# A change to a kernel

A Trainium2 kernel in Tile for eight cores. Each change is traced through the code before it is run; then its result is given, and at the end why.

## The inputs

From the reference program:

~~~python
D_MODEL = 4096
BATCH = 1
SEQ = 512
DEPTH = 1
N_MEM = 256
D_MIX = D_MODEL
HEAD_DIM = 128
ATT_WIDTH = D_MIX // 2
ATT_HEADS = ATT_WIDTH // HEAD_DIM
ATT_KV_HEADS = 4
KV_WIDTH = ATT_KV_HEADS * HEAD_DIM
WINDOW = 128
BLOCK = 128
ROPE_THETA = 500000.0
ROT_DIM = HEAD_DIM // 4
LRU_WIDTH = D_MIX // 4
LRU_BLOCKS = 8
LRU_BLOCK_DIM = LRU_WIDTH // LRU_BLOCKS
CONV_WIDTH = 4
CONV_PAD = (2, 1)
LRU_C = 8.0
MEM_HEADS = 4
MEM_WIDTH = D_MIX // 4
MEM_HEAD_DIM = MEM_WIDTH // MEM_HEADS
EPS = 1e-6
SPLIT_WIDTHS = [ATT_WIDTH, KV_WIDTH, KV_WIDTH, LRU_WIDTH, MEM_WIDTH, ATT_WIDTH, LRU_WIDTH, MEM_WIDTH]
IN_WIDTH = sum(SPLIT_WIDTHS)
kernel_name = "hymba_bidir_swa_rglru_memxattn"
_drawn_inputs = setup_float32
def setup_float32(seed: int = 0) -> dict:
    key = jax.random.key(0)
    ks = jax.random.split(key, 20)
    f32 = jnp.float32
    nrm = lambda k, shape, scale: jax.random.normal(k, shape, f32) * scale
    gain = lambda k, shape: 1.0 + 0.1 * jax.random.normal(k, shape, f32)
    u = jax.random.uniform(ks[11], (DEPTH, 2, LRU_WIDTH), f32, 0.9, 0.999)
    a0 = jnp.power(u, 1.0 / LRU_C)
    lam = jnp.log(a0) - jnp.log1p(-a0)
    return {
        "x": nrm(ks[0], (BATCH, SEQ, D_MODEL), 1.0),
        "mem": nrm(ks[1], (BATCH, N_MEM, D_MODEL), 1.0),
        "pre_norm_gain": gain(ks[2], (DEPTH, D_MODEL)),
        "w_in": nrm(ks[3], (DEPTH, D_MODEL, IN_WIDTH), D_MODEL ** -0.5),
        "att_sink": nrm(ks[4], (DEPTH, ATT_HEADS), 0.5),
        "conv_w": nrm(ks[5], (DEPTH, CONV_WIDTH, LRU_WIDTH), CONV_WIDTH ** -0.5),
        "conv_b": nrm(ks[6], (DEPTH, LRU_WIDTH), 0.02),
        "lru_w_a": nrm(ks[7], (DEPTH, 2, LRU_BLOCKS, LRU_BLOCK_DIM, LRU_BLOCK_DIM), LRU_BLOCK_DIM ** -0.5),
        "lru_b_a": nrm(ks[8], (DEPTH, 2, LRU_WIDTH), 0.02),
        "lru_w_x": nrm(ks[9], (DEPTH, 2, LRU_BLOCKS, LRU_BLOCK_DIM, LRU_BLOCK_DIM), LRU_BLOCK_DIM ** -0.5),
        "lru_b_x": nrm(ks[10], (DEPTH, 2, LRU_WIDTH), 0.02),
        "lru_lambda": lam,
        "mem_norm_gain": gain(ks[12], (DEPTH, D_MODEL)),
        "w_mem_kv": nrm(ks[13], (DEPTH, D_MODEL, 2 * MEM_WIDTH), D_MODEL ** -0.5),
        "att_out_gain": gain(ks[14], (DEPTH, ATT_WIDTH)),
        "lru_out_gain": gain(ks[15], (DEPTH, LRU_WIDTH)),
        "mem_out_gain": gain(ks[16], (DEPTH, MEM_WIDTH)),
        "w_out": nrm(ks[17], (DEPTH, D_MIX, D_MODEL), D_MIX ** -0.5),
        "post_norm_gain": gain(ks[18], (DEPTH, D_MODEL)),
    }
def setup_float32(seed=0):
    import zlib
    import numpy as np
    out = dict(_drawn_inputs(seed))
    spreads = {}
    factors = {'att_sink': 8.0, 'lru_b_a': 38.373, 'lru_b_x': 23.35}
    for name, (base, spread) in spreads.items():
        noise = np.random.default_rng([zlib.crc32(name.encode()), seed]).standard_normal(out[name].shape)
        drawn = base * np.exp(spread * noise) if base else spread * noise
        out[name] = __import__('jax').numpy.asarray(drawn.astype(out[name].dtype))
    for name, factor in factors.items():
        out[name] = (out[name] * factor).astype(out[name].dtype)
    return out
def setup_inputs():
    return {k: jnp.asarray(v).astype(jnp.bfloat16) for k, v in setup_float32(0).items()}
~~~

## The kernel

This version passes the check below.

~~~python
import numpy as np
from concourse import mybir, bass
AX = ("core_a", "core_b", "hbm")
ACT = mybir.ActivationFunctionType
OP = mybir.AluOpType
AXL = mybir.AxisListType
RING = 11
def input_shard_spec():
    return {
        "x": (None, None, AX),
        "mem": (None, None, AX),
        "pre_norm_gain": (None, AX),
        "mem_norm_gain": (None, AX),
        "att_sink": (None, AX),
        "conv_w": (None, None, AX),
        "conv_b": (None, AX),
        "lru_w_a": (None, None, AX, None, None),
        "lru_b_a": (None, None, AX),
        "lru_w_x": (None, None, AX, None, None),
        "lru_b_x": (None, None, AX),
        "lru_lambda": (None, None, AX),
        "att_out_gain": (None, AX),
        "lru_out_gain": (None, AX),
        "mem_out_gain": (None, AX),
        "w_out": (None, None, AX),
        "post_norm_gain": (None, AX),
    }
def _rope_tables():
    half = 16
    inv = np.power(np.float32(500000.0), -np.arange(half, dtype=np.float32) * 2.0 / 32)
    ang = np.arange(512, dtype=np.float32)[None, :] * inv[:, None]
    c, s = np.cos(ang), np.sin(ang)
    t = np.zeros((32, 2, 512), np.float32)
    t[:16, 0], t[16:, 0] = c, c
    t[:16, 1], t[16:, 1] = -s, s
    return t
def kernel(tc, ins, outs):
    nc = tc.nc
    bf = mybir.dt.bfloat16
    f32 = mybir.dt.float32
    out = outs[0]
    G8 = [list(range(8))]
    EPS = 1e-6
    pid = nc.partition_id()
    pair = (pid // 2) * 2
    w_in, w_kv, w_out = ins["w_in"], ins["w_mem_kv"], ins["w_out"]
    V, S, P, T = nc.vector, nc.scalar, nc.gpsimd, nc.tensor
    rope_d = nc.inline_tensor(_rope_tables(), name="rope_tab")
    E = mybir.EngineType
    SYNC = mybir.DependencyInfo(mybir.DependencyClass.Sync, mybir.DependencyReason.DATA)
    chain = []
    def paced(ins, depth):
        if len(chain) >= depth:
            tc.add_manual_dep(ins.ins, chain[-depth].ins.name, SYNC, reason="paced loads")
        chain.append(ins)
        return ins
    with (tc.sbuf_pool(name="sb", bufs=1) as sb, tc.psum_pool(name="pa", bufs=5) as pa, tc.psum_pool(name="pm", bufs=3) as pm,
          tc.manual_schedule(engines={E.PE, E.DVE, E.Activation, E.Pool, E.SP})):
        def acc():
            return pa.tile([128, 512], f32, name="acc", tag="acc")
        def mis(shape, dt=f32):
            return pm.tile(shape, dt, name="mis", tag="mis")
        def b2(shape, name):
            return sb.tile(shape, bf, name=name, tag="b2", bufs=5)
        def s4(shape, name):
            return sb.tile(shape, f32, name=name, tag="s4", bufs=5)
        def ring(shape, name):
            return sb.tile(shape, bf, name=name, tag="wring", bufs=RING)
        def wsrc(w, j, off, ncol):
            v = w[0, :, bass.ds(off, ncol)]
            return v.rearrange("(r j p) n -> j p r n", j=4, p=128)[j]
        def load256(w, name, j, off, depth=3):
            t = ring([128, 8, 256], f"{name}{j}")
            paced(nc.sync.dma_start(out=t[:], in_=wsrc(w, j, off, 256)), depth)
            return t
        def load128(tiles, name, j, off, depth=3):
            if j % 2 == 0:
                tiles.append(ring([128, 2, 8, 128], f"{name}{j}"))
            paced(nc.sync.dma_start(out=tiles[-1][:, j % 2], in_=wsrc(w_in, j, off, 128)), depth)
        gv = sb.tile([8, 128], bf, name="gv")
        S.dma_start(out=gv[0:4, :], in_=ins["pre_norm_gain"][0].rearrange("(a n) -> a n", n=128))
        S.dma_start(out=gv[4:8, :], in_=ins["mem_norm_gain"][0].rearrange("(a n) -> a n", n=128))
        xs = sb.tile([128, 4, 512], bf, name="xs")
        xsrc = ins["x"][0].rearrange("(r p) n -> p r n", p=128)
        for a in range(2):
            nc.sync.dma_start(out=xs[:, :, a * 256:(a + 1) * 256], in_=xsrc[:, :, a * 256:(a + 1) * 256])
        ms = b2([128, 2, 512], "ms")
        S.dma_start(out=ms[:], in_=ins["mem"][0].rearrange("(r p) n -> p r n", p=128))
        ident = sb.tile([128, 128], bf, name="ident")
        P.memset(ident[:], 0.0)
        P.affine_select(out=ident[:], in_=ident[:], compare_op=OP.not_equal, fill=1.0, base=0, pattern=[[-1, 128]], channel_multiplier=1)
        onesf = sb.tile([128, 128], f32, name="onesf")
        V.memset(onesf[:], 1.0)
        onesb = sb.tile([128, 1], bf, name="onesb")
        V.memset(onesb[:], 1.0)
        mhalf = sb.tile([128, 16], f32, name="mhalf")
        V.memset(mhalf[:], -0.5)
        ssx = sb.tile([128, 8], f32, name="ssx")
        V.memset(ssx[:], 0.0)
        xl = sb.tile([128, 516], f32, name="xl")
        V.memset(xl[:, 0:2], 0.0)
        V.memset(xl[:, 514:516], 0.0)
        identf = sb.tile([128, 128], f32, name="identf")
        V.tensor_copy(identf[:], ident[:])
        wq, wk, wx, wm = [], [], [], []
        wq.append(load256(w_in, "wq", 0, pid * 256))
        load128(wk, "wk", 0, pid * 64 + (pid % 2) * 448 + 2048)
        xTmt = [b2([128, 2, 512], f"xTm{j}") for j in range(2)]
        xTm = [xTmt[j // 2][:, j % 2, :] for j in range(4)]
        memTm = b2([128, 4, 256], "memTm")
        vps = mis([128, 32], bf)
        T.transpose(vps[:, 0:8], gv[:], ident[0:8, 0:8])
        gT = sb.tile([128, 8], f32, name="gT")
        V.tensor_copy(gT[:], vps[:, 0:8])
        for j in range(4):
            tp = mis([128, 512], bf)
            for r in range(4):
                T.transpose(tp[:, r * 128:(r + 1) * 128], xs[:, r, j * 128:(j + 1) * 128], ident[:])
            V.tensor_scalar(xTm[j], tp[:], gT[:, j:j + 1], None, OP.mult)
        for j2 in range(2):
            tp = mis([128, 2, 256], bf)
            for a in range(2):
                for r in range(2):
                    j = 2 * j2 + a
                    T.transpose(tp[:, a, r * 128:(r + 1) * 128], ms[:, r, j * 128:(j + 1) * 128], ident[:])
            for a in range(2):
                V.tensor_scalar(memTm[:, 2 * j2 + a, :], tp[:, a, :], gT[:, 4 + 2 * j2 + a:5 + 2 * j2 + a], None, OP.mult)
        junk = sb.tile([128, 512], bf, name="junk")
        for r in range(4):
            S.activation(junk[:], xs[:, r, :], ACT.Square, accum_out=ssx[:, r:r + 1])
        for r in range(2):
            S.activation(junk[:], ms[:, r, :], ACT.Square, accum_out=ssx[:, 4 + r:5 + r])
        xT = [sb.tile([128, 8, 512], bf, name=f"xT{j}", tag="xT", bufs=4) for j in range(4)]
        memT = sb.tile([128, 8, 4, 256], bf, name="memT", tag="m16")
        ssall = sb.tile([128, 8, 8], f32, name="ssall")
        kqall = sb.tile([128, 2, 8, 512], bf, name="kqall", tag="g16")
        mkvall = sb.tile([128, 16, 256], bf, name="mkvall")
        c1 = tc.collective(replica_groups=G8, shared_outs=[t[:] for t in xT] + [ssall[:], memT[:], kqall[:], mkvall[:]], sems=10)
        cc = c1.__enter__()
        def bcast(k, dst, src, paced_depth=None):
            inc = cc.remote_dma_broadcast_einops(dst, src, remote_sem=cc.sems[k], repeat="R p f -> S p R f")
            trig = cc.last_trigger
            cc.wait_inc(cc.sems[k], inc, acquire=[dst])
            if paced_depth is not None:
                paced(trig, paced_depth)
        bcast(0, xT[0][:], xTm[0], 99)
        wq.append(load256(w_in, "wq", 1, pid * 256))
        load128(wk, "wk", 1, pid * 64 + (pid % 2) * 448 + 2048)
        bcast(1, xT[1][:], xTm[1], 3)
        wq.append(load256(w_in, "wq", 2, pid * 256))
        bcast(4, ssall[:], ssx[:])
        load128(wk, "wk", 2, pid * 64 + (pid % 2) * 448 + 2048)
        bcast(2, xT[2][:], xTm[2], 3)
        wq.append(load256(w_in, "wq", 3, pid * 256))
        load128(wk, "wk", 3, pid * 64 + (pid % 2) * 448 + 2048)
        bcast(3, xT[3][:], xTm[3], 3)
        for j in range(4):
            load128(wx, "wx", j, pid * 128 + 3072)
        vec = sb.tile([16, 128], bf, name="vec")
        rows = {}
        n = 0
        for key, cnt in (("conv_w", 4), ("conv_b", 1), ("lru_b_a", 2), ("lru_b_x", 2), ("lru_lambda", 2),
                         ("att_out_gain", 2), ("lru_out_gain", 1), ("mem_out_gain", 1)):
            rows[key] = n
            src = ins[key]
            src = src[0] if len(src.shape) == 3 else src[0].rearrange("(a n) -> a n", n=128)
            S.dma_start(out=vec[n:n + cnt, :], in_=src)
            n += cnt
        nvec = n
        rope = sb.tile([32, 2, 512], f32, name="rope")
        S.dma_start(out=rope[:], in_=rope_d[:])
        lw = sb.tile([128, 4, 128], bf, name="lw")
        for d in range(2):
            S.dma_start(out=lw[:, d, :], in_=ins["lru_w_a"][0, d, 0])
            S.dma_start(out=lw[:, 2 + d, :], in_=ins["lru_w_x"][0, d, 0])
        sinkb = sb.tile([128, 2], bf, name="sinkb")
        S.dma_start(out=sinkb[:], in_=ins["att_sink"][0:1, :].to_broadcast([128, 2]))
        pgb = sb.tile([128, 512], bf, name="pgb")
        S.dma_start(out=pgb[:], in_=ins["post_norm_gain"][0:1, :].to_broadcast([128, 512]))
        mask = sb.tile([128, 384], f32, name="mask")
        P.memset(mask[:], 0.0)
        P.affine_select(out=mask[:], in_=mask[:], compare_op=OP.is_ge, fill=-1e30, base=0, pattern=[[1, 384]], channel_multiplier=-1)
        P.affine_select(out=mask[:], in_=mask[:], compare_op=OP.is_ge, fill=-1e30, base=256, pattern=[[-1, 384]], channel_multiplier=1)
        ps = [acc() for _ in range(3)]
        def phase_a(j, parts=(2, 0, 1)):
            for i in parts:
                for R in range(8):
                    lhs = wk[j // 2][:, j % 2, R, :] if i == 2 else wq[j][:, R, i * 128:(i + 1) * 128]
                    T.matmul(ps[i][:], lhs, xT[j][:, R, :], start=(j == 0 and R == 0), stop=(j == 3 and R == 7))
        def stream(lhs, src, dst, inserts=()):
            todo = dict(inserts)
            for n in range(32):
                if n in todo:
                    todo.pop(n)()
                j, R = divmod(n, 8)
                T.matmul(dst, lhs(j, R), src(j, R), start=(n == 0), stop=(n == 31))
            assert not todo, todo
        def xj(j, R):
            return xT[j][:, R, :]
        def stream_x(tiles, dst, inserts=()):
            stream(lambda j, R: tiles[j // 2][:, j % 2, R, :], xj, dst, inserts)
        phase_a(0)
        phase_a(1)
        vps = mis([128, 32], bf)
        T.transpose(vps[:, 0:nvec], vec[0:nvec, :], ident[0:nvec, 0:nvec])
        vecT = sb.tile([128, 16], f32, name="vecT")
        V.tensor_copy(vecT[:, 0:nvec], vps[:, 0:nvec])
        def col(key, i=0):
            return vecT[:, rows[key] + i:rows[key] + i + 1]
        ss6 = sb.tile([128, 8], f32, name="ss6")
        V.tensor_reduce(ss6[:], ssall[:].rearrange("p r c -> p c r"), AXL.X, OP.add)
        V.tensor_scalar(ss6[:], ss6[:], 1.0 / 4096, EPS, OP.mult, OP.add)
        rs6 = sb.tile([128, 8], f32, name="rs6")
        P.tensor_tensor(rs6[:], ss6[:], mhalf[:, 0:8], OP.pow)
        diag = s4([128, 6, 128], "diag")
        for r in range(6):
            V.tensor_scalar(diag[:, r, :], identf[:], rs6[:, r:r + 1], None, OP.mult)
        phase_a(2)
        rbc = sb.tile([128, 512], f32, name="rbc")
        rbm = sb.tile([128, 256], f32, name="rbm")
        bp = mis([128, 512])
        T.matmul(bp[:], onesf[:], diag[:, 0:4, :], start=True, stop=True)
        bp2 = mis([128, 512])
        T.matmul(bp2[:, 0:256], onesf[:], diag[:, 4:6, :], start=True, stop=True)
        S.copy(rbc[:], bp[:])
        S.copy(rbm[:], bp2[:, 0:256])
        lam = vecT[:, rows["lru_lambda"]:rows["lru_lambda"] + 2]
        sp = sb.tile([128, 8], f32, name="sp")
        V.tensor_scalar(sp[:, 0:2], lam, -1.0, None, OP.mult)
        V.tensor_tensor(sp[:, 2:4], lam, sp[:, 0:2], OP.min)
        S.activation(sp[:, 4:6], sp[:, 2:4], ACT.Exp)
        S.activation(sp[:, 6:8], sp[:, 4:6], ACT.Ln, bias=1.0)
        V.tensor_scalar(sp[:, 0:2], sp[:, 0:2], 0.0, None, OP.max)
        V.tensor_tensor(sp[:, 0:2], sp[:, 0:2], sp[:, 6:8], OP.add)
        Ap = sb.tile([128, 4], f32, name="Ap")
        V.tensor_scalar(Ap[:, 0:2], sp[:, 0:2], -4.0, None, OP.mult)
        V.tensor_scalar(Ap[:, 2:4], sp[:, 0:2], 4.0, None, OP.mult)
        hvec = sb.tile([128, 16], f32, name="hvec")
        V.tensor_scalar(hvec[:, 0:nvec], vecT[:, 0:nvec], 0.5, None, OP.mult)
        def hcol(key, i=0):
            return hvec[:, rows[key] + i:rows[key] + i + 1]
        sinkf = sb.tile([128, 2], f32, name="sinkf")
        V.tensor_copy(sinkf[:], sinkb[:])
        phase_a(3, (2,))
        kvq = b2([128, 2, 512], "kvq")
        V.tensor_tensor(kvq[:, 0, :], ps[2][:], rbc[:], OP.mult)
        bcast(5, kqall[:, 0], kvq[:, 0, :])
        for a in range(2):
            bcast(8 + a, memT[:, :, 2 * a:2 * a + 2, :].rearrange("p r j m -> p r (j m)"), memTm[:, 2 * a:2 * a + 2, :].rearrange("p j m -> p (j m)"))
        phase_a(3, (0, 1))
        for j in range(4):
            load128(wm, "wm", j, pid * 128 + 4096)
        wzl = []
        for j in range(4):
            load128(wzl, "wzl", j, pid * 128 + 7168)
        wmk = [load256(w_kv, "wmk", j, pid * 128 + (pid % 2) * 896) for j in range(4)]
        wza = [load256(w_in, "wza", j, pid * 256 + 5120) for j in range(4)]
        wzm = []
        for j in range(4):
            load128(wzm, "wzm", j, pid * 128 + 8192)
        wo = []
        for m in (4, 5, 0, 1, 2, 3, 6, 7):
            t = ring([128, 4, 512], f"wo{m}")
            paced(nc.sync.dma_start(out=t[:], in_=w_out[0, m * 512:(m + 1) * 512, :].rearrange("(a p) n -> p a n", p=128)), 3)
            wo.append((m, t))
        wo = dict(wo)
        qn = sb.tile([128, 2, 512], bf, name="qn")
        V.tensor_tensor(qn[:, 0, :], ps[0][:], rbc[:], OP.mult)
        V.tensor_tensor(qn[:, 1, :], ps[1][:], rbc[:], OP.mult)
        shuf = [(i + 16) % 32 for i in range(32)]
        def do_rope(t):
            sh = sb.tile([32, 512], bf, name="rsh")
            a = sb.tile([32, 512], bf, name="rt1")
            V.stream_shuffle(sh[:], t[0:32, :], shuf)
            V.tensor_tensor(a[:], t[0:32, :], rope[:, 0, :], OP.mult)
            V.tensor_tensor(sh[:], sh[:], rope[:, 1, :], OP.mult)
            V.tensor_tensor(t[0:32, :], a[:], sh[:], OP.add)
        do_rope(qn[:, 0, :])
        do_rope(qn[:, 1, :])
        xps = acc()
        stream_x(wx, xps[:])
        V.tensor_tensor(xl[:, 2:514], xps[:], rbc[:], OP.mult)
        kv = sb.tile([128, 2, 512], bf, name="kv")
        V.tensor_copy(kv[:], kqall[:, 0, bass.ds(pair, 2), :])
        kT = kv[:, 0, :]
        do_rope(kT)
        vsb = sb.tile([128, 4, 128], bf, name="vsb")
        def v_transp():
            vp = mis([128, 512], bf)
            for kb in range(4):
                T.transpose(vp[:, kb * 128:(kb + 1) * 128], kv[:, 1, kb * 128:(kb + 1) * 128], ident[:])
            S.copy(vsb[:], vp[:].rearrange("p (a b) -> p a b", a=4))
        mx = sb.tile([128, 8], f32, name="mx")
        nmx = sb.tile([128, 8], f32, name="nmx")
        es = sb.tile([128, 8], f32, name="es")
        dn = sb.tile([128, 8], f32, name="dn")
        rd = sb.tile([128, 8], f32, name="rd")
        yatt = sb.tile([128, 2, 512], bf, name="yatt")
        sq = sb.tile([128, 4, 512], bf, name="sq")
        scale = 128.0 ** -0.5
        smx, pns, pts, yps = {}, {}, {}, {}
        def span(i):
            klo, khi = max(0, i - 1) * 128, min(4, i + 2) * 128
            return klo, khi, khi - klo
        def score(h, i):
            u = h * 4 + i
            klo, khi, nk = span(i)
            mo = 128 if i == 0 else 0
            sps = mis([128, 512])
            T.matmul(sps[:, 0:nk], qn[:, h, i * 128:(i + 1) * 128], kT[:, klo:khi], start=True, stop=True)
            s_ = sb.tile([128, 384], f32, name="s_", bufs=4)
            V.tensor_tensor_reduce(s_[:, 0:nk], sps[:, 0:nk], mask[:, mo:mo + nk], scale, sinkf[:, h:h + 1], OP.add, OP.max, mx[:, u:u + 1])
            V.tensor_scalar(nmx[:, u:u + 1], mx[:, u:u + 1], -1.0, None, OP.mult)
            S.activation(s_[:, 0:nk], s_[:, 0:nk], ACT.Exp, bias=nmx[:, u:u + 1], accum_out=dn[:, u:u + 1])
            S.activation(es[:, u:u + 1], sinkf[:, h:h + 1], ACT.Exp, bias=nmx[:, u:u + 1])
            smx[u] = s_
        def norm_p(h):
            hs = slice(h * 4, h * 4 + 4)
            V.tensor_tensor(dn[:, hs], dn[:, hs], es[:, hs], OP.add)
            V.reciprocal(rd[:, hs], dn[:, hs])
            for i in range(4):
                nk, u = span(i)[2], h * 4 + i
                pn = sb.tile([128, 384], bf, name="pn", bufs=4)
                V.tensor_scalar(pn[:, 0:nk], smx[u][:, 0:nk], rd[:, u:u + 1], None, OP.mult)
                pns[u] = pn
        def transp_p(h, i):
            nk, u = span(i)[2], h * 4 + i
            ptp = mis([128, 384], bf)
            for b in range(nk // 128):
                T.transpose(ptp[:, b * 128:(b + 1) * 128], pns[u][:, b * 128:(b + 1) * 128], ident[:])
            pt = sb.tile([128, 384], bf, name="pt", bufs=4)
            S.copy(pt[:, 0:nk], ptp[:, 0:nk])
            pts[u] = pt
        def pv(h, i):
            if i == 0:
                yps[h] = acc()
            klo, khi, nk = span(i)
            for b in range(nk // 128):
                T.matmul(yps[h][:, i * 128:(i + 1) * 128], vsb[:, klo // 128 + b, :], pts[h * 4 + i][:, b * 128:(b + 1) * 128], start=(b == 0), stop=(b == nk // 128 - 1))
            if i == 3:
                V.tensor_copy(yatt[:, h, :], yps[h][:])
                S.activation(sq[:, h, :], yatt[:, h, :], ACT.Square)
        xc = sb.tile([128, 512], f32, name="xc")
        V.tensor_scalar(xc[:], xl[:, 0:512], col("conv_w", 0), col("conv_b"), OP.mult, OP.add)
        for i in range(1, 4):
            V.scalar_tensor_tensor(xc[:], xl[:, i:i + 512], col("conv_w", i), xc[:], OP.mult, OP.add)
        xcb = sb.tile([128, 512], bf, name="xcb")
        V.tensor_copy(xcb[:], xc[:])
        mps = acc()
        stream_x(wm, mps[:], {6: v_transp, 16: lambda: score(0, 0), 20: lambda: score(0, 1), 24: lambda: score(0, 2), 28: lambda: score(0, 3)})
        V.tensor_tensor(kvq[:, 1, :], mps[:], rbc[:], OP.mult)
        bcast(6, kqall[:, 1], kvq[:, 1, :])
        norm_p(0)
        zps_l = acc()
        tr = s4([128, 2, 512], "tr")
        ti = s4([128, 2, 512], "ti")
        la = s4([128, 2, 512], "la")
        lt = s4([128, 2, 512], "lt")
        def gate(d, k):
            g = mis([128, 512])
            T.matmul(g[:], lw[:, 2 * k + d, :], xcb[:], start=True, stop=True)
            S.activation((ti if k else tr)[:, d, :], g[:], ACT.Tanh, scale=0.5, bias=hcol("lru_b_x" if k else "lru_b_a", d))
        stream_x(wzl, zps_l[:], {1: lambda: gate(0, 0), 3: lambda: gate(1, 0), 5: lambda: gate(0, 1), 7: lambda: gate(1, 1),
                                 10: lambda: score(1, 0), 13: lambda: score(1, 1), 16: lambda: score(1, 2), 19: lambda: score(1, 3),
                                 22: lambda: transp_p(0, 0), 25: lambda: transp_p(0, 1), 28: lambda: transp_p(0, 2), 31: lambda: transp_p(0, 3)})
        norm_p(1)
        for d in range(2):
            S.activation(la[:, d, :], tr[:, d, :], ACT.Exp, scale=Ap[:, d:d + 1], bias=Ap[:, d:d + 1])
            S.activation(lt[:, d, :], tr[:, d, :], ACT.Tanh, scale=Ap[:, 2 + d:3 + d], bias=Ap[:, 2 + d:3 + d])
        def gate_evac(z, ysrc, hg, ydst):
            zz = s4([128, 2, 512], "zz")
            V.tensor_tensor(zz[:, 0, :], z, rbc[:], OP.mult)
            S.activation(zz[:, 1, :], zz[:, 0, :], ACT.Tanh, scale=0.5)
            V.scalar_tensor_tensor(zz[:, 0, :], zz[:, 1, :], 1.0, zz[:, 0, :], OP.add, OP.mult)
            V.scalar_tensor_tensor(ydst, ysrc, hg, zz[:, 0, :], OP.mult, OP.mult)
        mp = [acc(), acc()]
        mkv = b2([128, 2, 256], "mkv")
        def mem_proj(a, inserts):
            stream(lambda j, R: wmk[j][:, R, a * 128:(a + 1) * 128], lambda j, R: memT[:, R, j, :], mp[a][:, 0:256], inserts)
            V.tensor_tensor(mkv[:, a, :], mp[a][:, 0:256], rbm[:], OP.mult)
        def pv_head(h):
            for i in range(4):
                pv(h, i)
        mem_proj(0, {8: lambda: pv_head(0), 20: lambda: transp_p(1, 0), 24: lambda: transp_p(1, 1), 28: lambda: transp_p(1, 2)})
        V.tensor_tensor(tr[:], la[:], la[:], OP.mult)
        V.scalar_tensor_tensor(tr[:], tr[:], 1.0, lt[:], OP.add, OP.mult)
        S.activation(lt[:], tr[:], ACT.Sqrt, scale=0.25)
        for d in range(2):
            V.scalar_tensor_tensor(ti[:, d, :], ti[:, d, :], 1.0, xc[:], OP.add, OP.mult)
        V.tensor_tensor(ti[:], ti[:], lt[:], OP.mult)
        mem_proj(1, {0: lambda: transp_p(1, 3), 12: lambda: pv_head(1)})
        bcast(7, mkvall[:].rearrange("p (r a) f -> p r (a f)", a=2), mkv[:].rearrange("p a f -> p (a f)"))
        V.tensor_tensor_scan(tr[:, 0, :], la[:, 0, :], ti[:, 0, :], 0.0, OP.mult, OP.add)
        V.tensor_tensor_scan(tr[:, 1, ::-1], la[:, 1, ::-1], ti[:, 1, ::-1], 0.0, OP.mult, OP.add)
        ylru = sb.tile([128, 512], bf, name="ylru")
        V.tensor_tensor(ylru[:], tr[:, 0, :], tr[:, 1, :], OP.add)
        S.activation(sq[:, 2, :], ylru[:], ACT.Square)
        ygl = sb.tile([128, 512], bf, name="ygl")
        gate_evac(zps_l[:], ylru[:], hcol("lru_out_gain"), ygl[:])
        kq2 = sb.tile([128, 2, 512], bf, name="kq2")
        V.tensor_copy(kq2[:], kqall[:, 1, bass.ds(pair, 2), :])
        msel = sb.tile([128, 3, 256], bf, name="msel")
        V.tensor_copy(msel[:, 0:2, :], mkvall[:, bass.ds(pair * 2, 2), :])
        V.tensor_copy(msel[:, 2, :], mkvall[:, bass.ds(pair * 2 + 2 + pid % 2, 1), :])
        c1.__exit__(None, None, None)
        yLM = sb.tile([128, 2, 8, 512], bf, name="yLM", tag="m16")
        yL, yM = yLM[:, 0], yLM[:, 1]
        ssyall = sb.tile([128, 8, 12], f32, name="ssyall")
        yA = sb.tile([128, 2, 8, 512], bf, name="yA", tag="g16")
        c2 = tc.collective(replica_groups=G8, shared_outs=[yLM[:], yA[:], ssyall[:]], sems=5)
        cc = c2.__enter__()
        bcast(0, yL, ygl[:])
        mmx = sb.tile([128, 4], f32, name="mmx")
        mdn = sb.tile([128, 4], f32, name="mdn")
        vm = sb.tile([128, 256], bf, name="vm")
        msb, mpn, mpt = {}, {}, {}
        def vm_transp():
            vmp = mis([128, 256], bf)
            for b in range(2):
                T.transpose(vmp[:, b * 128:(b + 1) * 128], msel[:, 2, b * 128:(b + 1) * 128], ident[:])
            S.copy(vm[:], vmp[:])
        def mscore(r):
            sps = mis([128, 512])
            for t in range(2):
                T.matmul(sps[:, 0:256], kq2[:, t, r * 128:(r + 1) * 128], msel[:, t, :], start=(t == 0), stop=(t == 1))
            V.tensor_reduce(mmx[:, r:r + 1], sps[:, 0:256], AXL.X, OP.max)
            V.tensor_scalar(mmx[:, r:r + 1], mmx[:, r:r + 1], -1.0 / 16, None, OP.mult)
            s_ = sb.tile([128, 384], f32, name="s_", bufs=4)
            S.activation(s_[:, 0:256], sps[:, 0:256], ACT.Exp, scale=1.0 / 16, bias=mmx[:, r:r + 1], accum_out=mdn[:, r:r + 1])
            msb[r] = s_
        def mnorm():
            V.reciprocal(mdn[:], mdn[:])
            for r in range(4):
                pn = sb.tile([128, 384], bf, name="pn", bufs=4)
                V.tensor_scalar(pn[:, 0:256], msb[r][:, 0:256], mdn[:, r:r + 1], None, OP.mult)
                mpn[r] = pn
        def mtransp(r):
            ptp = mis([128, 384], bf)
            for b in range(2):
                T.transpose(ptp[:, b * 128:(b + 1) * 128], mpn[r][:, b * 128:(b + 1) * 128], ident[:])
            pt = sb.tile([128, 384], bf, name="pt", bufs=4)
            S.copy(pt[:, 0:256], ptp[:, 0:256])
            mpt[r] = pt
        yga = b2([128, 2, 512], "yga")
        za0 = acc()
        stream(lambda j, R: wza[j][:, R, 0:128], xj, za0[:])
        gate_evac(za0[:], yatt[:, 0, :], hcol("att_out_gain", 0), yga[:, 0, :])
        bcast(1, yA[:, 0], yga[:, 0, :])
        za1 = acc()
        ymem = sb.tile([128, 512], bf, name="ymem")
        def mem_pv():
            ymp = acc()
            for r in range(4):
                for b in range(2):
                    T.matmul(ymp[:, r * 128:(r + 1) * 128], vm[:, b * 128:(b + 1) * 128], mpt[r][:, b * 128:(b + 1) * 128], start=(b == 0), stop=(b == 1))
            V.tensor_copy(ymem[:], ymp[:])
            S.activation(sq[:, 3, :], ymem[:], ACT.Square)
        def last_score():
            mscore(3)
            mnorm()
        stream(lambda j, R: wza[j][:, R, 128:256], xj, za1[:],
               {0: lambda: (vm_transp(), mscore(0)), 4: lambda: mscore(1), 8: lambda: mscore(2), 12: last_score})
        gate_evac(za1[:], yatt[:, 1, :], hcol("att_out_gain", 1), yga[:, 1, :])
        bcast(2, yA[:, 1], yga[:, 1, :])
        zm = acc()
        stp_, ssy = {}, sb.tile([128, 12], f32, name="ssy")
        def stats():
            stp = mis([128, 12])
            for r in range(4):
                rsl = slice(r * 128, (r + 1) * 128)
                for t in range(2):
                    T.matmul(stp[:, r:r + 1], sq[:, t, rsl], onesb[:], start=(t == 0), stop=(t == 1))
                T.matmul(stp[:, 4 + r:5 + r], sq[:, 2, rsl], onesb[:], start=True, stop=True)
                T.matmul(stp[:, 8 + r:9 + r], sq[:, 3, rsl], onesb[:], start=True, stop=True)
            V.tensor_copy(ssy[:], stp[:])
            bcast(3, ssyall[:], ssy[:])
        stream_x(wzm, zm[:], {1: lambda: mtransp(0), 3: lambda: mtransp(1), 5: lambda: mtransp(2), 7: lambda: mtransp(3), 12: mem_pv, 24: stats})
        ygm = sb.tile([128, 512], bf, name="ygm")
        gate_evac(zm[:], ymem[:], hcol("mem_out_gain"), ygm[:])
        bcast(4, yM, ygm[:])
        ry = sb.tile([128, 12], f32, name="ry")
        V.tensor_reduce(ry[:], ssyall[:].rearrange("p r c -> p c r"), AXL.X, OP.add)
        V.tensor_scalar(ry[:, 0:4], ry[:, 0:4], 1.0 / 2048, EPS, OP.mult, OP.add)
        V.tensor_scalar(ry[:, 4:12], ry[:, 4:12], 1.0 / 1024, EPS, OP.mult, OP.add)
        P.tensor_tensor(ry[:], ry[:], mhalf[:, 0:12], OP.pow)
        c2.__exit__(None, None, None)
        ot = [s4([128, 2, 512], f"o{r}") for r in range(2)]
        o = [ot[r // 2][:, r % 2, :] for r in range(4)]
        oss = sb.tile([128, 4], f32, name="oss")
        ossall = [sb.tile([128, 8, 1], f32, name=f"ossall{r}") for r in range(4)]
        osum = sb.tile([128, 4], f32, name="osum")
        fa = [sb.tile([128, 8, 512], bf, name=f"fa{r}", tag="xT", bufs=4) for r in range(4)]
        c3 = tc.collective(replica_groups=G8, shared_outs=[t[:] for t in fa + ossall], sems=8)
        cc = c3.__enter__()
        def grp_l(r):
            a = acc()
            for R in range(8):
                T.matmul(a[:], yL[:, R, r * 128:(r + 1) * 128], wo[4 + R // 4][:, R % 4, :], start=(R == 0), stop=(R == 7))
            S.activation(o[r], a[:], ACT.Copy, scale=ry[:, 4 + r:5 + r])
        def grp_a(r):
            a = acc()
            for t in range(2):
                for R in range(8):
                    k = 2 * R + t
                    T.matmul(a[:], yA[:, t, R, r * 128:(r + 1) * 128], wo[k // 4][:, k % 4, :], start=(R == 0 and t == 0), stop=(R == 7 and t == 1))
            V.scalar_tensor_tensor(o[r], a[:], ry[:, r:r + 1], o[r], OP.mult, OP.add)
        def grp_m(r):
            a = acc()
            for R in range(8):
                T.matmul(a[:], yM[:, R, r * 128:(r + 1) * 128], wo[6 + R // 4][:, R % 4, :], start=(R == 0), stop=(R == 7))
            V.scalar_tensor_tensor(o[r], a[:], ry[:, 8 + r:9 + r], o[r], OP.mult, OP.add)
        def finish(r):
            S.activation(junk[:], o[r], ACT.Square, accum_out=oss[:, r:r + 1])
            bcast(r, ossall[r][:], oss[:, r:r + 1])
            V.tensor_tensor(o[r], o[r], pgb[:], OP.mult)
            V.tensor_reduce(osum[:, r:r + 1], ossall[r][:].rearrange("p r c -> p c r"), AXL.X, OP.add)
            V.tensor_scalar(osum[:, r:r + 1], osum[:, r:r + 1], 1.0 / 4096, EPS, OP.mult, OP.add)
            P.tensor_tensor(osum[:, r:r + 1], osum[:, r:r + 1], mhalf[:, 0:1], OP.pow)
            f = sb.tile([128, 512], bf, name="f", bufs=2)
            V.scalar_tensor_tensor(f[:], o[r], osum[:, r:r + 1], xs[:, r, :], OP.mult, OP.add)
            bcast(4 + r, fa[r][:], f[:])
            nc.sync.dma_start(out=out[0, r * 128:(r + 1) * 128, :].rearrange("p (r n) -> p r n", r=8), in_=fa[r][:])
        for r in range(2):
            grp_l(r)
            grp_a(r)
        for r in range(2):
            grp_m(r)
            finish(r)
        for r in range(2, 4):
            grp_l(r)
            grp_a(r)
            grp_m(r)
            finish(r)
        c3.__exit__(None, None, None)
~~~

## The check

Each version is built for the chip and then run in the instruction-level simulator with its race detector on. The run must end, and the outputs must be finite and agree with the reference within bounds. A version can fail by a data race, a semaphore race, a deadlock, NaN or inf, wrong values, a read of memory that it has not written, or a refusal by the build. The simulator fills memory that was never written with NaN and refuses most reads of bytes that still belong to an earlier tile. Tile gives a tile its slot at its first write; tiles of one tag take their slots in the order in which the code first writes them, while other ready work may be reordered; a deadlock over slots is found when the kernel is built.

## Change 1, to the kernel above

~~~diff
--- before.py
+++ after.py
@@ -1,5 +1,6 @@
 import numpy as np
 from concourse import mybir, bass
+from concourse.libnrt import PhysicalAddress, get_dma_mask_from_physical, logical_to_physical_core_id
 AX = ("core_a", "core_b", "hbm")
 ACT = mybir.ActivationFunctionType
 OP = mybir.AluOpType
@@ -518,8 +519,19 @@
             P.tensor_tensor(osum[:, r:r + 1], osum[:, r:r + 1], mhalf[:, 0:1], OP.pow)
             f = sb.tile([128, 512], bf, name="f", bufs=2)
             V.scalar_tensor_tensor(f[:], o[r], osum[:, r:r + 1], xs[:, r, :], OP.mult, OP.add)
-            bcast(4 + r, fa[r][:], f[:])
-            nc.sync.dma_start(out=out[0, r * 128:(r + 1) * 128, :].rearrange("p (r n) -> p r n", r=8), in_=fa[r][:])
+            for arm in tc.SwitchCoreId([E.Pool, E.SP], n=128):
+                me = arm.logical % 8
+                phys = logical_to_physical_core_id(arm.logical - me, arm.node_id_4) % 128
+                pa_ = PhysicalAddress.from_phys(phys, node_id=arm.node_id_4)
+                mask = get_dma_mask_from_physical(int(arm) % 128, phys)
+                cc.remote_dma(fa[r][:, me, :], f[:], remote_sem=cc.sems[4 + r], pid=pa_.pnc, routing_id=pa_.rid, dma_engine_mask=mask)
+                if me == 0:
+                    n_in = 0
+                    for k in range(8):
+                        src = logical_to_physical_core_id(arm.logical + k, arm.node_id_4) % 128
+                        n_in += bin(get_dma_mask_from_physical(src, phys)).count("1")
+                    cc.wait_inc(cc.sems[4 + r], n_in, acquire=[fa[r][:]])
+                    nc.sync.dma_start(out=out[0, r * 128:(r + 1) * 128, :].rearrange("p (r n) -> p r n", r=8), in_=fa[r][:])
         for r in range(2):
             grp_l(r)
             grp_a(r)
~~~

### Trace

1. The diff, hunk by hunk.
   - Import hunk: three names from `concourse.libnrt` are added. No buffer is touched.
   - `finish` hunk: `bcast(4 + r, fa[r][:], f[:])` and the unconditional output DMA go. A `tc.SwitchCoreId([E.Pool, E.SP], n=128)` block replaces them. Each arm sends `f` to `fa[r][:, me, :]` on one core; arms with `me == 0` also wait on `cc.sems[4 + r]` and store `fa[r]` to `out`.
   - Touched: `f` (2 slots), `fa[r]` (tag `xT`, 4 slots), semaphores 4 to 7 of `c3`. No PSUM bank, pool size or tile shape changes.

2. Imported names: `PhysicalAddress.from_phys`, `get_dma_mask_from_physical` and `logical_to_physical_core_id` are all used inside the arm, and the local `pa_` does not shadow the pool `pa`, which `acc()` still needs. `bin(...)` and `count` need an integer mask; the body of the function is not printed. `src` and `n_in` are local to `finish`, and neither `out` nor `r` is rebound.

3. Destination core. For arm logical 0, `me = 0` and the destination is logical 0. For logical 3, `me = 3` and `arm.logical - me = 0`. For logical 7, `me = 7` and the destination is 0 again. For logical 8, a new group starts at 8, and logical 127 gives `me = 7`, base 120. So every group of eight sends to its first member.

4. Destination bytes. `f` is [128, 512] bf16 and `fa[r][:, me, :]` is [128, 512], 1024 bytes per partition. Core 0 receives at offsets 0, 1024, ..., 7168 of the 8192-byte row. The eight writes are disjoint and together fill `fa[r]`. Is the slot order the output column order? The store rearranges columns as `(r n)` with r=8, so slot k goes to columns 512k to 512k+511. `x` is sharded over `AX` on the last dimension, and the passing code selects weight columns with `pid * 256`, so rank equals `pid`. The old einops broadcast put rank R at index R of `S p R f`; the new index `me` agrees provided `arm.logical % 8` is that rank. No printed line denies this.

5. Count on the semaphore. The sender uses `mask = get_dma_mask_from_physical(int(arm) % 128, phys)`. The receiver sums popcounts for `src` from logical 0 to 7 towards its own `phys`. At k=0 the term is its own send; at k=3 it is core 3's mask; at k=7 core 7's. If `int(arm)` is the physical id, each receiver term equals the sender's mask. The code takes one increment per engine in the mask. The Trainium skill says on DMA that each participating engine's last descriptor is a strongly ordered +1, and that only the full count means all data has landed; the wait is for the full sum. How `remote_dma` itself forms its remote count is not printed.

6. Could another increment meet the wait? The four calls use `sems[4]`, `sems[5]`, `sems[6]`, `sems[7]`, while `bcast(r, ossall[r][:], ...)` uses 0 to 3. `sems=8` covers the indices. Each is waited on once, for its total, so no partial sum stands for an earlier chunk. On cores 1 to 7 nothing arrives on 4 to 7 and nothing waits there; their arms skip the wait. No core waits for an increment that is never sent.

7. May a remote send overwrite `xT` bytes still in use at core 0? `fa[r]` takes the slot of `xT[r]`, last read by `stream_x(wzm, ...)` and the `wza` streams. The tiles are still listed in `shared_outs=[t[:] for t in fa + ossall]`, so the destination is declared at entry to `c3` exactly as for the broadcast. A core's first `f` also depends on `ossall[0]`, to which every core contributes after `finish(0)` computes `oss`. On core 0 that follows its `grp_m(0)`, which reads `yM`, and `yM` was sent after `zm` consumed the last `xT` reads. Thus core 0's contribution at `bcast(r, ossall[r][:], ...)` comes after its reads of all `xT`, and every sender needs that contribution first. The data order closes this independently.

8. Reuse of `f`. Slots go 0, 1, 0, 1 for r=0..3. At r=2 the `scalar_tensor_tensor` overwrites the bytes sent at r=0. Is the send finished? Core 3's arm holds no `cc.wait_inc` on `sems[4]` any more; formerly each core waited on all arrivals, its own included. The remote DMA is given `f[:]` as its source operand, so Tile sees a read of the tile, and the release of a tile depends on all its accessors. The tracking must then be of DMA completion, since issue alone does not finish the read; the lines inside `remote_dma` that carry this are not printed. This remains the weakest ordering point, with r=2 and r=3 as the trips that matter.

9. Branches and engines. Arms name Pool and SP. The store is `nc.sync`, which is SP, and the passing code issues its transfers through a collective whose trigger is paced separately. Which engine `remote_dma` and `wait_inc` use is unprinted, but Pool plausibly covers the remote side. Within an arm with `me == 0` the store reads `fa[r]` after `wait_inc(..., acquire=[fa[r][:]])`, so the read is ordered behind all eight sends. Tile schedules a conditional as a unit; the DVE and ScalarE work of the next `finish` stays outside it, and the `ossall` exchange for r+1 needs no result from this block. Core 0 waiting for sends of r cannot hold back a peer: each peer's `f` for r needs only core 0's `oss[r]`, broadcast earlier in `finish(r)`. No cycle forms.

10. Uneven arms. Acquire of `fa[r]` is traced in arms with `me == 0` and does not run on cores 1 to 7. Those cores never read `fa`, so no unwritten bytes are consumed.

11. Who writes `out`? Previously every core stored the whole [512, 4096] result. Now cores 1 to 7 store nothing. If each core has its own `out` and all are compared, seven stay NaN. The eight full stores of the passing code carried no mutual ordering, so a single shared `out` would have been eight unordered writers; private buffers are the likelier arrangement. Whether the comparison takes the first core's or every core's is in no printed line. The input specification names sharded inputs only, and the result is one whole array, which core 0 still writes completely: rows 0-127 at r=0 through 384-511 at r=3.

12. Weighing. The count, slots, semaphores and reuse of `xT` all close on printed lines. The riskiest new access is the remote write into `fa[r]` and its store, closed by `cc.wait_inc(cc.sems[4 + r], n_in, acquire=[fa[r][:]])`. Two doubts stay: unwritten outputs on seven cores, giving NaN if they are compared, and completion tracking of `f` on the senders. Neither is shown to fail. The forecast is a narrow pass, with NaN in the output next in rank.

Verdict before the run: it passes the check (chance of passing: 56 in 100).

### Result

The version passed the check.

## Why change 1 passed

A near version read memory that it had not written, or went out of bounds:

~~~text
concourse.bass_interp.WorkerFailure: Worker process crashed during simulation: 2 (exit code 1), 4 (exit code 1), 5 (exit code 1), 6 (exit code 1), 7 (exit code 1), 8 (exit code 1)
Worker 2 raised RuntimeError: Attempt to read data for sbuf tensor fa0_1099 (id: 162) accessed memory that's potentially conflicting with
- xT0_194 (line 134, id: 23)
(The other workers' errors are in this exception's `raised`, and on stderr.)
~~~

From that version to this one:

~~~diff
--- before.py
+++ after.py
@@ -520,5 +520,5 @@
             f = sb.tile([128, 512], bf, name="f", bufs=2)
             V.scalar_tensor_tensor(f[:], o[r], osum[:, r:r + 1], xs[:, r, :], OP.mult, OP.add)
-            for arm in tc.SwitchCoreId([E.Pool], n=128):
+            for arm in tc.SwitchCoreId([E.Pool, E.SP], n=128):
                 me = arm.logical % 8
                 phys = logical_to_physical_core_id(arm.logical - me, arm.node_id_4) % 128
@@ -532,5 +532,5 @@
                         n_in += bin(get_dma_mask_from_physical(src, phys)).count("1")
                     cc.wait_inc(cc.sems[4 + r], n_in, acquire=[fa[r][:]])
-            nc.sync.dma_start(out=out[0, r * 128:(r + 1) * 128, :].rearrange("p (r n) -> p r n", r=8), in_=fa[r][:])
+                    nc.sync.dma_start(out=out[0, r * 128:(r + 1) * 128, :].rearrange("p (r n) -> p r n", r=8), in_=fa[r][:])
         for r in range(2):
             grp_l(r)
~~~

The easiest place to break is who reads `fa[r]`. After the change only a core with `me == 0` receives the eight pushes, so only there do bytes of `fa[r]` exist. In the near version the store stood after the switch, so every core ran it. On the seven others nothing had been written through `fa[r]`, whose slot, by its `xT` tag, had held `xT[r]`. The message shows this: worker 2 is refused a read of `fa0`, in conflict with `xT0`, and six workers (2 and 4 to 8) are listed as crashed. Which core each worker number stands for is not printed, nor are the errors of the other five.

Here the store is indented under `if me == 0:`, after `cc.wait_inc(cc.sems[4 + r], n_in, acquire=[fa[r][:]])`. By default that call executes nothing and holds no engine; it makes the later read in the same arm wait for `n_in`, the sum of the eight senders' masks. The arms now issue an SP DMA, which fits `[E.Pool, E.SP]` replacing `[E.Pool]`; no run isolates that edit. The rule that a read of bytes still belonging to an earlier tile is refused is the checker's. The pass also shows that the check accepts `out` stored from the `me == 0` core only. It settles nothing about the chip.

The trace in hindsight. The forecast was right. Step 10 decided it: cores 1 to 7 "never read `fa`", because the store sits under `if me == 0:`; the near version's crash is that read. Step 9 rightly closed the store with the acquire.

Step 6 is false in "On cores 1 to 7 nothing arrives on 4 to 7 and nothing waits there": their arms announce no count, but the join after the switch pads them up to the largest count over the arms, and the end of the kernel waits for every announced count. Its conclusion stands, since the padding supplies what those cores wait for.

The pass settles the doubt of step 11: seven cores without a store do not fail the check. It also shows no reported fault in the reuse of `f` in step 8. Step 5 assumed that `int(arm)` is the physical id, and steps 8 and 9 leaned on the unprinted body of `remote_dma`. Step 12 is therefore false in saying that the count and semaphores "all close on printed lines": step 5 itself says that how `remote_dma` forms its count is not printed.

To carry over. When a broadcast becomes a gather to one core, check that every read of the gathered tile, the final store included, runs only on the receiving core and after the acquire for the full count.
